# A change to a kernel

A Trainium2 kernel in raw Bass. Each change is traced through the code before it is run; then its result is given, and at the end why.

## The inputs

From the reference program:

~~~python
D_MODEL = 1024
BATCH = 1
SEQ = 1024
DEPTH = 1
CHUNK = 64
HEAD_DIM = 64
RWKV_HEADS = 8
D_RWKV = RWKV_HEADS * HEAD_DIM
SB_HEADS = 8
D_SB = SB_HEADS * HEAD_DIM
DECAY_LORA = 64
AAA_LORA = 64
GATE_LORA = 128
D_FF = 4 * D_MODEL
Q_BLOCK = 128
DEEPNORM_ALPHA = (2.0 * DEPTH) ** 0.25
DEEPNORM_BETA = (8.0 * DEPTH) ** -0.25
LN_EPS = 1e-5
ADALN_EPS = 1e-6
GN_EPS = 64e-5
RW_SIZES = (D_RWKV, D_RWKV, D_RWKV, DECAY_LORA, AAA_LORA, GATE_LORA)
REST_SIZES = (D_SB, D_SB, D_SB, D_MODEL, D_MODEL)
D_SHIFT = sum(RW_SIZES)
D_IN = D_SHIFT + sum(REST_SIZES)
kernel_name = 'rwkv7_stickbreaking_hybrid_deepnorm_adaln'
_drawn_inputs = setup_inputs
def setup_inputs(seed: int = 0) -> dict:
    key = jax.random.key(seed)
    ks = jax.random.split(key, 28)
    nrm = lambda i, shape, s: jax.random.normal(ks[i], shape, jnp.float32) * s
    L = DEPTH
    beta = DEEPNORM_BETA
    col_scale = jnp.concatenate([
        jnp.ones((2 * D_RWKV,), jnp.float32), jnp.full((D_RWKV,), beta, jnp.float32),
        jnp.ones((DECAY_LORA + AAA_LORA + GATE_LORA + 2 * D_SB,), jnp.float32),
        jnp.full((D_SB,), beta, jnp.float32), jnp.ones((2 * D_MODEL,), jnp.float32)])
    return {
        'x': nrm(0, (BATCH, SEQ, D_MODEL), 1.0),
        'c': nrm(1, (BATCH, D_MODEL), 1.0),
        'w_ada': nrm(2, (L, D_MODEL, 6 * D_MODEL), D_MODEL ** -0.5),
        'b_ada': nrm(3, (L, 6 * D_MODEL), 0.02),
        'w_in': nrm(4, (L, D_MODEL, D_IN), D_MODEL ** -0.5) * col_scale,
        'mu_shift': jax.random.uniform(ks[5], (L, D_SHIFT), jnp.float32),
        'rw_w0': jax.random.uniform(ks[6], (L, D_RWKV), jnp.float32, -6.0, 1.0),
        'rw_w2': nrm(7, (L, DECAY_LORA, D_RWKV), 0.1 * DECAY_LORA ** -0.5),
        'rw_a0': nrm(8, (L, D_RWKV), 0.5),
        'rw_a2': nrm(9, (L, AAA_LORA, D_RWKV), 0.5 * AAA_LORA ** -0.5),
        'rw_g2': nrm(10, (L, GATE_LORA, D_RWKV), GATE_LORA ** -0.5),
        'rw_kk': 0.85 + nrm(11, (L, D_RWKV), 0.05),
        'rw_ka': 1.0 + nrm(12, (L, D_RWKV), 0.05),
        'rw_rk': nrm(13, (L, RWKV_HEADS, HEAD_DIM), 0.1),
        'rw_gn_g': 1.0 + nrm(14, (L, D_RWKV), 0.05),
        'rw_gn_b': nrm(15, (L, D_RWKV), 0.02),
        'w_branch_a': nrm(16, (L, D_RWKV, D_MODEL), beta * D_RWKV ** -0.5),
        'w_branch_b': nrm(17, (L, D_SB, D_MODEL), beta * D_SB ** -0.5),
        'w_out': nrm(18, (L, D_MODEL, D_MODEL), beta * D_MODEL ** -0.5),
        'ln1_g': 1.0 + nrm(19, (L, D_MODEL), 0.05),
        'ln1_b': nrm(20, (L, D_MODEL), 0.02),
        'w_ff1': nrm(21, (L, D_MODEL, D_FF), beta * D_MODEL ** -0.5),
        'b_ff1': nrm(22, (L, D_FF), 0.02),
        'w_ff2': nrm(23, (L, D_FF, D_MODEL), beta * D_FF ** -0.5),
        'b_ff2': nrm(24, (L, D_MODEL), 0.02),
        'ln2_g': 1.0 + nrm(25, (L, D_MODEL), 0.05),
        'ln2_b': nrm(26, (L, D_MODEL), 0.02),
    }
def setup_inputs(seed=0):
    import zlib
    import numpy as np
    out = dict(_drawn_inputs(seed))
    spreads = {}
    factors = {'b_ada': 5.811,
     'rw_w2': 8.0,
     'rw_a0': 5.136,
     'rw_a2': 4.366,
     'rw_kk': 5.751,
     'rw_ka': 5.86,
     'rw_rk': 2.719,
     'rw_gn_g': 22.148,
     'rw_gn_b': 61.392,
     'ln1_b': 2.959,
     'b_ff1': 8.0,
     'b_ff2': 5.849,
     'ln2_b': 2.806}
    for name, (base, spread) in spreads.items():
        noise = np.random.default_rng([zlib.crc32(name.encode()), seed]).standard_normal(out[name].shape)
        drawn = base * np.exp(spread * noise) if base else spread * noise
        out[name] = __import__('jax').numpy.asarray(drawn.astype(out[name].dtype))
    for name, factor in factors.items():
        out[name] = (out[name] * factor).astype(out[name].dtype)
    return out
~~~

## The kernel

This version passes the check below. Parts that the changes do not touch are left out, as marked.

~~~python
from contextlib import ExitStack
import numpy as np
import concourse.bass as bass
from concourse import mybir
F32 = mybir.dt.float32
BF16 = mybir.dt.bfloat16
ALU = mybir.AluOpType
ACT = mybir.ActivationFunctionType
ds = bass.ds
P = 128
SEQ = 1024
D = 1024
KT = D // P
TT = SEQ // P
HALF = 512
DR = 512
PAIRS = DR // P
HD = 64
DFF = 4 * D
LORA_W, LORA_A, LORA_G = 64, 64, 128
D_SHIFT = 3 * DR + LORA_W + LORA_A + LORA_G
NSH = D_SHIFT // P
COL_Q, COL_K, COL_V = D_SHIFT, D_SHIFT + DR, D_SHIFT + 2 * DR
COL_GA, COL_GB = D_SHIFT + 3 * DR, D_SHIFT + 3 * DR + D
CH = 64
ALPHA = 2.0 ** 0.25
LN_EPS, ADALN_EPS, GN_EPS = 1e-5, 1e-6, 64e-5
DECAY = float(np.exp(-0.5))
EARLY_OUT = 4
ROWS = {}
_at = 0
for _name, _n in (("mu", NSH), ("w0", 8 * PAIRS), ("bff1", DFF // P), ("bada", 6 * KT)):
    ROWS[_name] = (_at, _n)
# ... lines 34 to 50 stand in the diff
    t[:, CT["misc"], 0] = i[:, 0] < HD
    t[:, CT["misc"], 1] = i[:, 0] >= HD
    t[:, CT["misc"], 2] = ADALN_EPS
# ... lines 54 to 59 stand in the diff
def credit(eng, sems):
    for s in sems:
        eng.sem_inc(s, 1)
class Turn:
    def __init__(self, p, dp, f, n):
# ... lines 65 to 87 left out
def weight_buffers(es, nc, tag, units):
    return [[es.enter_context(nc.sbuf_tensor(f"{tag}_{n}{u}", [P, KT, P], d)) for u in range(units)]
            for n, d in (("stage", F32), ("whi", BF16), ("wlo", BF16))]
def first_weights(nc, tag, buffers, source):
# ... lines 92 to 97 left out
    def split_hi(act, u):
        act.wait_ge(s_in[u], 16 * len(source(u, 0)))
        act.activation(hi[u][:], stage[u][:], ACT.Copy).then_inc(s_hi[u], 1)
# ... lines 101 to 106 left out
def split_stream(es, nc, tag, count, units, source, w_used, buffers=None):
# ... lines 108 to 112 left out
    def load_step(sp, i):
        col = i * P if isinstance(i, int) else sp.snap(i * P)
# ... lines 115 to 151 left out
ADA = {n: i * KT for i, n in enumerate(("sh1", "sc1", "g1", "sh2", "sc2", "g2"))}
ADA_PARTS = 6 * D // HALF
CPH = HALF // P
def phase_start(nc, g, a):
    with ExitStack() as es:
        sb = lambda n, s, d=F32: es.enter_context(nc.sbuf_tensor(n, s, d))
        psum = lambda n, w=HALF: es.enter_context(nc.psum_tensor(n, [P, w], F32))
        sem = lambda n: nc.alloc_semaphore(n)
        rows, crows = sb("rows", [P, P]), sb("crows", [KT, P])
# ... lines 161 to 181 left out
        NB = 4
# ... lines 183 to 232 left out
            pe.transpose(ps[0][:, 0:P], rows[:], g.tile("ident"))
# ... lines 234 to 244 left out
                    last = pe.transpose(h_ps[n % NB][:, j * P:(j + 1) * P], x[4 * h + j][:, kt * P:(kt + 1) * P], g.tile("ident"))
# ... lines 246 to 281 left out
        def _(act):
# ... lines 283 to 296 left out
            for n in range(NH):
# ... lines 298 to 303 left out
                act.activation(hf[n % NB][:], h_ps[n % NB], ACT.Identity, bias=g.ada[:, ADA["sh1"] + kt:ADA["sh1"] + kt + 1],
                               scale=g.ada[:, ADA["sc1"] + kt:ADA["sc1"] + kt + 1]).then_inc(s_hf, 1)
# ... lines 306 to 433 left out
def merge_source(a):
    w, wa, wb = (t[0].rearrange("(k p) n -> p k n", p=P) for t in (a["w_in"], a["w_branch_a"], a["w_branch_b"]))
# ... lines 436 to 443 left out
def phase_stick(nc, g, a):
    with ExitStack() as es:
        sem = lambda n: nc.alloc_semaphore(n)
        flat = lambda t: t.rearrange("p a n -> p (a n)")
# ... lines 448 to 451 left out
        o32, ahead = (es.enter_context(nc.sbuf_tensor(f"sb_{n}", [P, SEQ], F32)) for n in ("o32", "ahead"))
# ... lines 453 to 506 left out
            dve.tensor_copy(ahead[:, SEQ - P:SEQ], g.tile("ahead")).then_inc(s_zero, 1)
# ... lines 508 to 524 left out
        def _(pe):
# ... lines 526 to 542 left out
            def scores(n):
# ... lines 544 to 552 left out
                for b in range(0, nk, HALF):
                    b1 = min(nk, b + HALF)
                    for e in range(2):
                        rows = slice(HD * e, HD * e + HD)
# ... lines 557 to 568 left out
                                            g.tile("ident"))
# ... lines 570 to 606 left out
        def _(act):
# ... lines 608 to 634 left out
            def output(n):
# ... lines 636 to 639 left out
                act.activation(o32[:, i * P:(i + 1) * P], ops[:, n % 4 * P:(n % 4 + 1) * P], ACT.Copy).then_inc(s_o, 1)
                if i == LAST:
                    act.wait_ge(s_o, n + 1)
                    act.activation(g.c_hi[:, p + PAIRS, :], o32[:], ACT.Copy).then_inc(s_ohi, 1)
# ... lines 644 to 663 left out
def phase_recurrence(nc, g, a):
    with ExitStack() as es:
        sb = lambda n, s=(P, HALF): es.enter_context(nc.sbuf_tensor(f"rec_{n}", list(s), F32))
        bank = lambda n: es.enter_context(nc.psum_tensor(f"rw_{n}", [P, HALF], F32))
        NB, NT, NC, B = 8, 4, 8, 32
        TURNS = 2 * PAIRS
        wa_s, g_s = sb("wa_s"), sb("g_s")
        th, zgs = g.z[:, NSH - 2, :], g.z[:, NSH - 1, :]
        sg, av, cum, eN, kkr, tmp, k2 = (sb(n) for n in "sg av cum eN kkr tmp k2".split())
        eE, eI, w1, aN = sg, cum, sg, sb("aN")
        ar = [sb(f"ar{f}", (P, 2, HALF)) for f in range(2)]
        rk = [sb(f"rk{f}") for f in range(4)]
        wc = [sb(f"wc{f}", (P, NC)) for f in range(2)]
        bt, kt_, bh, kh = (sb(n) for n in "bt kt bh kh".split())
        kn, vn = (sb(n, (P, NT, P)) for n in "kn vn".split())
# ... lines 679 to 694 stand in the diff
        v_stage, v_hi, v_lo = value_weights(g)
        v = values(g)
        load_next, split_next, cut_next, _ = first_weights(nc, "sb", qk_buffers(g), qk_source(a))
        block = es.enter_context(nc.Block())
        c8 = lambda t: t[:].rearrange("p (c n) -> p c n", n=CH)
        q4 = lambda ps: ps[:].rearrange("p (j n) -> p j n", n=P)
        half4 = lambda ps, h: ps[:, h * 2 * P:(h + 1) * 2 * P].rearrange("p (j n) -> p j n", n=CH)
        flat = lambda t: t.rearrange("p b n -> p (b n)")
        at8 = ROWS["w0"][0]
        W0, A0, KK, KA, RK, GG, GB, OMKA = range(8)
        col = lambda t, n: g.cols[:, at8 + 8 * (t // 2) + n:at8 + 8 * (t // 2) + n + 1]
        tok = lambda t: slice(t % 2 * HALF, (t % 2 + 1) * HALF)
        zs = lambda off, t: g.z[:, off + t // 2, tok(t)]
        out_of = lambda c, t: c[:, t // 2, tok(t)]
        inside = lambda t: 0 <= t < TURNS
        def wait(eng, t, name, j=None):
            k = per_turn.get(name, 1)
            if t >= 0:
                eng.wait_ge(s[name], t * k + (k if j is None else j))
        @block.sync
        def _(sp):
            sp.dma_start(wa_s[0:LORA_W, :], a["rw_w2"][0]).then_inc(s["wa"], 16)
            sp.dma_start(wa_s[LORA_W:P, :], a["rw_a2"][0]).then_inc(s["wa"], 16)
            sp.dma_start(g_s[:], a["rw_g2"][0]).then_inc(s["gs"], 16)
            wait(sp, TURNS - 1, "rk")
            wait(sp, TURNS - 1, "RT")
# ... lines 721 to 724 left out
        def _(pool):
            def front(n):
                wait(pool, n, "cum")
                pool.tensor_tensor(sg[:], cum[:], sg[:], ALU.subtract).then_inc(s["cumE"], 1)
                wait(pool, n, "eN")
                wait(pool, n, "a")
                wait(pool, n - 1, "BT")
                pool.tensor_tensor(aN[:], av[:], eN[:], ALU.mult).then_inc(s["aN"], 1)
                wait(pool, n, "eE")
                wait(pool, n, "kkr")
                pool.tensor_tensor(w1[:], kkr[:], eE[:], ALU.mult).then_inc(s["w1"], 1)
                wait(pool, n, "eI")
                pool.tensor_tensor(ar[n % 2][:, 1, :], zs(0, n), eI[:], ALU.mult).then_inc(s["RT"], 1)
                wait(pool, n, "k2")
                wait(pool, n - 1, "M2")
                wait(pool, n - 1, "KhT")
                pool.tensor_tensor(kt_[:], k2[:], eN[:], ALU.mult).then_inc(s["KT"], 1)
# ... lines 742 to 758 left out
        def _(act):
            act.activation(th[0:LORA_W, :], th[0:LORA_W, :], ACT.Tanh).then_inc(s["th"], 1)
            act.activation(zgs, zgs, ACT.Sigmoid).then_inc(s["th"], 1)
            def keys(n):
                if not inside(n):
                    return
                wait(act, n - 1, "BT")
                wait(act, n - 1, "w1")
                act.activation(kkr[:], zs(4, n), ACT.Copy, scale=col(n, KK)).then_inc(s["kkr"], 1)
                wait(act, n - 1, "ss")
                act.activation(tmp[:], zs(4, n), ACT.Square, scale=col(n, KK)).then_inc(s["sq"], 1)
            def decay_rate(n):
                if not inside(n):
                    return
                wait(act, n - 1, "AT")
                wait(act, n, "lw")
                act.activation(sg[:], F[:], ACT.Sigmoid, bias=col(n, W0)).then_inc(s["sg"], 1)
            def learning_rate(n):
                if not inside(n):
                    return
# ... lines 779 to 785 stand in the diff
                wait(act, n - 1, "KT")
                wait(act, n, "cum")
                act.activation(eN[:], cum[:], ACT.Exp, scale=DECAY).then_inc(s["eN"], 1)
                wait(act, n, "cumE")
# ... lines 790 to 798 stand in the diff
            def state_maps(l):
# ... lines 800 to 807 stand in the diff
                if not inside(l):
                    return
                wait(act, l, "out")
                wait(act, l - 2, "var")
                for c2 in range(2):
                    act.activation(c8(ysb[l % 2])[:, c2::2, :], half4(HY[c2], 1), ACT.Copy).then_inc(s["ysb"], 1)
            def centred(l):
# ... lines 815 to 818 left out
                act.activation(yc[l % 2][:], TL[:], ACT.Copy).then_inc(s["yc"], 1)
            def squared(l):
# ... lines 821 to 823 left out
                act.activation(ysb[l % 2][:], TL[:], ACT.Square).then_inc(s["sqy"], 1)
            def deviation(l):
# ... lines 826 to 828 left out
                act.activation(ri[:], TL[:, 0:NB], ACT.Sqrt, bias=g.misc(4), scale=1.0 / HD).then_inc(s["sd"], 1)
            def high(ll):
                if not inside(ll):
                    return
                wait(act, ll, "y4")
                act.activation(out_of(g.c_hi, ll), yc[ll % 2][:], ACT.Copy).then_inc(s["yhi"], 1)
            def value_weight(kt):
                if kt == 0:
                    act.wait_ge(s["vw"], 16)
                act.activation(v_hi[:, kt, :], v_stage[:, kt, :], ACT.Copy).then_inc(s["vhi"], 1)
            def turn(t):
                f, n, l, ll, lll = t % 2, t + 1, t - 1, t - 2, t - 3
                wait(act, t, "M0")
# ... lines 842 to 872 stand in the diff
                if t == TURNS - 1:
                    for kt in range(KT):
                        value_weight(kt)
            act.wait_ge(s["th"], 2)
            decay_rate(0)
            keys(0)
            learning_rate(0)
# ... lines 880 to 883 left out
            def value(tt):
                act.wait_ge(s["vmm"], tt + 1)
                act.activation(v[tt // 4][:, :, tt % 4 * P:tt % 4 * P + P], (BAB + BCD)[tt % 4][:].rearrange("p (a n) -> p a n", n=P),
                               ACT.Copy).then_inc(s["vout"], 1)
# ... lines 888 to 904 left out
            high(end)
            split_next(act, 0)
            value(6)
            split_next(act, 1)
            value(7)
        @block.vector
# ... lines 911 to 919 stand in the diff
                if not inside(n):
                    return
                wait(dve, n, "sg")
                wait(dve, n - 1, "RT")
                dve.tensor_tensor_scan(cum[:], g.reset[:], sg[:], 0.0, ALU.mult, ALU.add).then_inc(s["cum"], 1)
            def keys(n):
                if not inside(n):
                    return
                wait(dve, n, "a")
                wait(dve, n - 1, "KT")
                dve.tensor_scalar(k2[:], av[:], col(n, KA), col(n, OMKA), ALU.mult, ALU.add).then_inc(s["t"], 1)
                wait(dve, n, "t")
                dve.tensor_tensor(k2[:], k2[:], zs(4, n), ALU.mult).then_inc(s["k2"], 1)
            def norms(n):
                if not inside(n):
                    return
                wait(dve, n, "ss")
                wait(dve, n - 1, "bc")
                dve.tensor_scalar(rn[:], F[:, 0:NB], 1e-24, None, ALU.max).then_inc(s["ssm"], 1)
                wait(dve, n, "ssm")
                dve.reciprocal(rn[:], rn[:]).then_inc(s["rn"], 1)
            def writes(n):
                if not inside(n):
                    return
                wait(dve, n, "aN")
                wait(dve, n - 1, "M0")
                wait(dve, n - 1, "BhT")
                dve.tensor_tensor(bt[:], kkr[:], aN[:], ALU.mult).then_inc(s["BT"], 1)
            def ends(n):
                if not inside(n):
                    return
                wait(dve, n, "eI")
                wait(dve, n - 2, "S")
                dve.tensor_copy(wc[n % 2][:], eI[:, CH - 1::CH]).then_inc(s["wc"], 1)
                wait(dve, n, "k2")
                dve.scalar_tensor_tensor(rk[n % 4][:], zs(0, n), col(n, RK), k2[:], ALU.mult, ALU.mult).then_inc(s["rk"], 1)
            def reads(n):
                if not inside(n):
                    return
                wait(dve, n, "bc")
                wait(dve, n, "w1")
                dve.scalar_tensor_tensor(ar[n % 2][:, 0, :], w1[:], -1.0, F[:], ALU.mult, ALU.mult).then_inc(s["AT"], 1)
            over_chunks = lambda t: wc[t % 2][:].unsqueeze(2).to_broadcast([P, NC, CH])
            def write_hats(t):
                wait(dve, t, "wc")
                wait(dve, t, "BT")
                wait(dve, t - 1, "bnT")
                dve.tensor_tensor(c8(bh), c8(bt), over_chunks(t), ALU.mult).then_inc(s["BhT"], 1)
            def key_hats(t):
                wait(dve, t, "KT")
                wait(dve, t - 1, "knT")
                dve.tensor_tensor(c8(kh), c8(kt_), over_chunks(t), ALU.mult).then_inc(s["KhT"], 1)
# ... lines 972 to 980 left out
            def state(l, c):
                if not inside(l):
                    return
                wait(dve, l, "ch", c + 1)
                if c == 0:
# ... lines 986 to 1000 stand in the diff
                wait(dve, l, "bo")
                dve.tensor_tensor(rk[l % 4][:], TL[:], zs(8, l), ALU.mult).then_inc(s["bv"], 1)
            def inverse_deviation(l):
                if not inside(l):
# ... lines 1005 to 1007 left out
            def normalised(ll):
                if not inside(ll):
                    return
                wait(dve, ll, "rb")
                wait(dve, ll, "yc")
                dve.tensor_tensor(yc[ll % 2][:], yc[ll % 2][:], TL[:], ALU.mult).then_inc(s["y1"], 1)
            def gained(ll):
                if not inside(ll):
                    return
                wait(dve, ll, "y1")
                dve.tensor_scalar(yc[ll % 2][:], yc[ll % 2][:], col(ll, GG), col(ll, GB), ALU.mult, ALU.add).then_inc(s["y2"], 1)
            def added(ll):
                if not inside(ll):
                    return
                wait(dve, ll, "y2")
                wait(dve, ll, "bv")
                dve.tensor_tensor(yc[ll % 2][:], yc[ll % 2][:], rk[ll % 4][:], ALU.add).then_inc(s["y3"], 1)
            def gated(ll):
                if not inside(ll):
                    return
                wait(dve, ll, "y3")
# ... lines 1029 to 1044 stand in the diff
                                  ALU.mult).then_inc(s["M2e"], 1)
# ... lines 1046 to 1088 stand in the diff
                wait(dve, t, "X21")
# ... lines 1090 to 1095 stand in the diff
                dve.tensor_copy(flat(PQ[:, 0:4, :]), BA[:]).then_inc(s["PQd"], 1)
            cumulate(0)
            keys(0)
            norms(0)
            writes(0)
            ends(0)
            reads(0)
# ... lines 1103 to 1109 stand in the diff
            state(end, 0)
            gained(end - 2)
            added(end - 2)
            gated(end - 2)
            for c in range(1, 3):
                state(end, c)
            bonus(end - 1)
            for c in range(3, 7):
                state(end, c)
# ... lines 1119 to 1123 left out
            gated(end - 1)
            bonus(end)
            inverse_deviation(end)
            normalised(end)
            gained(end)
            added(end)
            gated(end)
# ... lines 1131 to 1157 stand in the diff
            def spread(dst, small, done):
                for j in range(NT):
                    for e in range(2):
                        last = pe.matmul(dst[heads[e], j * P:(j + 1) * P], small[:, 2 * j + e:2 * j + e + 1].to_broadcast([P, HD]), ident,
                                         start=True, stop=True)
                last.then_inc(s[done], 1)
            def norms(n):
                if not inside(n):
                    return
                wait(pe, n, "rn")
                spread(F, rn, "bc")
            def chain(l, c):
                if not inside(l):
                    return
                if c == 0:
                    wait(pe, l, "S0")
                    wait(pe, l, "ge")
                    wait(pe, l, "HY")
                else:
                    wait(pe, l, "S", c)
                for e in range(2):
                    last = pe.matmul(HY[c % 2][heads[e], c // 2 * HD:(c // 2 + 1) * HD], gt[heads[e], c, :], st[heads[e], c, :], start=False, stop=True,
                                     skip_group_check=True)
                last.then_inc(s["ch"], 1)
            def outputs(l):
# ... lines 1183 to 1185 left out
                wait(pe, l, "ze")
                for c in range(NC):
                    at = (4 + c // 2) * CH
                    for e in range(2):
                        last = pe.matmul(HY[c % 2][heads[e], at:at + CH], st[heads[e], c, :], zt[heads[e], c * CH:(c + 1) * CH], start=False, stop=True,
                                         skip_group_check=True)
                last.then_inc(s["out"], 1)
            def centre(l):
                if not inside(l):
                    return
                wait(pe, l, "ysb")
                wait(pe, l, "bv")
                pe.matmul(TL[:], g.tile("cent"), ysb[l % 2][:], start=True, stop=True).then_inc(s["cen"], 1)
# ... lines 1199 to 1211 left out
            def gate(ll):
                if not inside(ll):
                    return
                pe.wait_ge(s["gs"], 16)
                wait(pe, ll, "y1")
                pe.matmul(TL[:], g_s[:, ll // 2 * P:(ll // 2 + 1) * P], zgs[:, tok(ll)], start=True, stop=True).then_inc(s["gm"], 1)
            def bonus(l):
                if not inside(l):
                    return
                wait(pe, l, "rk")
                wait(pe, l - 1, "y4")
                pe.matmul(TL[:], bones, rk[l % 4][:], start=True, stop=True).then_inc(s["bo"], 1)
# ... lines 1224 to 1234 left out
            def state_terms(l):
                if not inside(l):
                    return
                wait(pe, l - 1, "ysb")
# ... lines 1239 to 1248 left out
            def answer_terms(l):
# ... lines 1250 to 1257 left out
                for j in range(NT):
                    at = (4 + j) * CH
                    for e in range(2):
                        for c2 in range(2):
                            last = pe.matmul(HY[c2][heads[e], at:at + CH], PQ[rows2[c2], 4 * e + j, HD:P], W[l % 2][rows2[c2], 4 * e + j, 0, :],
                                             start=False, stop=False, skip_group_check=True)
                last.then_inc(s["HY"], 1)
            def natural(t, name, src, ps):
                for j in range(NT):
                    last = pe.transpose(ps[:, j * P:(j + 1) * P], src[:, j * P:(j + 1) * P], ident)
                last.then_inc(s[name + "T"], 1)
# ... lines 1269 to 1288 stand in the diff
                for name in ("BT", "AT", "RT"):
                    wait(pe, t, name)
                wait(pe, l, "PQa")
                wait(pe, l, "PQd")
                for j in range(NT):
                    for c2 in range(2):
                        at = (2 * j + c2) * CH
                        for e in range(2):
                            pe.matmul(BAB[e][rows2[c2], (4 + j) * CH:(5 + j) * CH], bt[heads[e], at:at + CH], ar[f][heads[e], 1, at:at + CH],
                                      start=True, stop=True)
                for j in range(NT):
                    for q in range(4):
                        at, h = (2 * j + q // 2) * CH, q % 2
                        for e in range(2):
                            reads = ar[f][heads[e], 0, at:at + CH].rearrange("p (x n) -> p x n", x=2)
                            if h:
                                reads = ar[f][heads[e], 0, at + B:at + CH].unsqueeze(1).to_broadcast([HD, 2, B])
                            last = pe.matmul(BAB[e][quads[q], j * CH:(j + 1) * CH].rearrange("p (x n) -> p x n", x=2),
                                             bt[heads[e], at + h * B:at + h * B + B], reads, start=True, stop=True)
# ... lines 1308 to 1329 stand in the diff
                        for e in range(2):
# ... lines 1331 to 1373 stand in the diff
                last.then_inc(s["T12"], 1)
                wait(pe, t, "bne")
                for e, j, b in blocks:
                    for c2 in range(2):
                        last = pe.matmul(BA[rows2[c2], b * HD:(b + 1) * HD], mk[f][rows2[c2], b, 0, :], vn[rows2[c2], j, heads[e]], start=True, stop=True)
# ... lines 1379 to 1381 left out
                for name in ("TTm", "T12e", "ane", "mve"):
                    wait(pe, t, name)
                for e in range(2):
                    for j in range(NT):
                        b = 4 * e + j
                        for c2 in range(2):
                            last = pe.matmul(BAB[e][rows2[c2], j * P:(j + 1) * P], T64[rows2[c2], b, :], rhs[rows2[c2], b, :], start=True, stop=True)
# ... lines 1389 to 1396 stand in the diff
                turn(t)
            end = TURNS - 1
            queries_maps(end)
            state_terms(end)
            answer_terms(end)
            steps = {1 + c: [lambda c=c: chain(end, c)] for c in range(NC)}
            steps[0] = [lambda: deviations(end - 2)]
            steps[1] += [lambda: gate(end - 2)]
# ... lines 1405 to 1415 left out
            for tt in range(TT):
                if tt == 2:
                    wait(pe, end, "ze")
                    wait(pe, end, "ge")
# ... lines 1420 to 1429 left out
def phase_merge(nc, g, a):
    with ExitStack() as es:
        sb = lambda n, s, d=F32: es.enter_context(nc.sbuf_tensor(f"mg_{n}", s, d))
# ... lines 1433 to 1436 left out
        ps = [es.enter_context(nc.psum_tensor(f"mg_ps{u}", [P, SEQ], F32)) for u in range(4)]
# ... lines 1438 to 1508 left out
def gate_rows(es, nc, g):
    diag = [es.enter_context(nc.sbuf_tensor(f"gr_diag{u}", [P, CPH, P], F32)) for u in range(2)]
    ps = [es.enter_context(nc.psum_tensor(f"gr_ps{u}", [P, HALF], F32)) for u in range(2)]
# ... lines 1512 to 1518 left out
            dve.tensor_tensor(diag[x % 2][:], g.tile("ident").unsqueeze(1).to_broadcast([P, CPH, P]),
                              g.ada[:, at:at + CPH].unsqueeze(2).to_broadcast([P, CPH, P]), ALU.mult).then_inc(s_diag, 1)
# ... lines 1521 to 1537 left out
def phase_out(nc, g, a):
    with ExitStack() as es:
        sb = lambda n, s=(P, D), d=F32: es.enter_context(nc.sbuf_tensor(f"ou_{n}", list(s), d))
# ... lines 1541 to 1551 left out
        diagonals, spread, store, (s_row, rows) = gate_rows(es, nc, g)
        block = es.enter_context(nc.Block())
        whi, wlo = g.c_hi, g.c_lo
        w1 = a["w_ff1"][0].rearrange("(k p) n -> p k n", p=P)
        load_next, split_next, cut_next, next_ready = first_weights(nc, "ff1", ff_buffers(g), lambda u, i: [(slice(0, KT), w1[:, :, u * P:(u + 1) * P])])
        row = lambda t: t.p * (2 * P) + (2 * t.dp + t.f) * P
        tok = lambda t: ds(row(t), P)
        tile = lambda t: g.x1[:, ds(t.p * 2 + (2 * t.dp + t.f), 1), :].rearrange("p a n -> p (a n)")
        def wait(eng, t, name, k=1, j=None):
            if t is not None:
                eng.wait_ge(s[name], t.count(k, k if j is None else j))
# ... lines 1563 to 1578 left out
        def _(act):
# ... lines 1580 to 1582 left out
            def piece(t):
# ... lines 1584 to 1587 left out
                for kt in range(KT):
                    act.activation(hf[:, kt, :], turned[:, kt * P:(kt + 1) * P], ACT.Identity,
                                   bias=g.ada[:, ADA["sh2"] + kt:ADA["sh2"] + kt + 1],
                                   scale=g.ada[:, ADA["sc2"] + kt:ADA["sc2"] + kt + 1]).then_inc(s["hf"], 1)
# ... lines 1592 to 1629 left out
        def _(dve):
# ... lines 1631 to 1642 left out
            def scale(t, x):
# ... lines 1644 to 1672 left out
                dve.tensor_tensor(y[t.f][:], y[t.f][:], vec[:, 1, :], ALU.add).then_inc(s["bias"], 1)
# ... lines 1674 to 1694 left out
                    last = pe.transpose(turned[:, kt * P:(kt + 1) * P], yn[t.f][:, kt * P:(kt + 1) * P], g.tile("ident"))
# ... lines 1696 to 1719 left out
def ff_weights(nc, g, a):
    ff = Net()
    w1 = a["w_ff1"][0].rearrange("(k p) n -> p k n", p=P)
# ... lines 1723 to 1736 left out
def phase_mlp(nc, g, a, out):
    with ExitStack() as es:
        sb = lambda n, s, d=F32: es.enter_context(nc.sbuf_tensor(f"ff_{n}", s, d))
# ... lines 1740 to 1914 left out
def setup(nc, es):
    g = Net()
    sb = lambda n, s, d=F32: es.enter_context(nc.sbuf_tensor(n, s, d))
    g.const = sb("const", [P, len(CT), P])
    g.tile = lambda n: g.const[:, CT[n], :]
    g.misc = lambda n: g.const[:, CT["misc"], n:n + 1]
# ... lines 1921 to 1930 left out
def build(nc, a, out):
    with ExitStack() as es:
# ... lines 1933 to 1939 left out
        with ExitStack() as both:
# ... lines 1941 to 1947 left out
            g.ps = [es.enter_context(nc.psum_tensor(f"tokens_ps{u}", [P, D], F32)) for u in range(2)]
# ... lines 1949 to 1966 left out
~~~

## The check

Each version is built for the chip and then run in the instruction-level simulator with its race detector on. The run must end, and the outputs must be finite and agree with the reference within bounds. A version can fail by a data race, a semaphore race, a deadlock, NaN or inf, wrong values, a read of memory that it has not written, or a refusal by the build. The simulator fills memory that was never written with NaN and refuses most reads of bytes that still belong to an earlier tile.

## Change 1, to the kernel above

~~~diff
--- before.py
+++ after.py
@@ -34,17 +34,16 @@
     _at += _n
 ROWS["c"] = (P, KT)
 PAIR_ROWS = ("w0", "a0", "kk", "ka", "rk", "gng", "gnb")
-CT = {n: i for i, n in enumerate(("ident", "causal", "small", "small2", "bones", "cent", "ahead", "misc"))}
+CT = {n: i for i, n in enumerate(("ident", "causal", "small", "levels", "bones", "cent", "ahead", "misc"))}
 def constants():
     i, j = np.meshgrid(np.arange(P), np.arange(P), indexing="ij")
     t = np.zeros((P, len(CT), P), np.float32)
     t[:, CT["ident"]] = i == j
     t[:, CT["causal"]] = np.where(j < CH, i % CH < j % CH, i % CH <= j % CH)
     row, col, which = i % 32, j % 32, j // 32
-    lower = lambda s: (row // (2 * s) == col // (2 * s)) & (row % (2 * s) >= s) & (col % (2 * s) < s)
-    t[:, CT["small"]] = np.select([which == 0, which == 1, which == 2, which == 3],
-                                  [(row // 2 == col // 2) & (row < col), lower(2), lower(4), lower(8)])
-    t[:, CT["small2"]] = np.select([which == 0, which == 1], [lower(16), row == col], 0)
+    upper = lambda s: (row // (2 * s) == col // (2 * s)) & (row % (2 * s) < s) & (col % (2 * s) >= s)
+    t[:, CT["small"]] = np.select([which == 0, which == 1], [upper(1), row == col], 0)
+    t[:, CT["levels"]] = np.select([which == k for k in range(4)], [upper(2 << k) for k in range(4)])
     t[:, CT["bones"]] = i // HD == j // HD
     t[:, CT["cent"]] = (i == j) - (i // HD == j // HD) / np.float32(HD)
     t[:, CT["ahead"]] = j >= i
@@ -54,6 +53,7 @@
     t[:, CT["misc"], 3] = LN_EPS
     t[:, CT["misc"], 4] = GN_EPS
     t[:, CT["misc"], 5] = i[:, 0] % CH < CH // 2
+    t[:, CT["misc"], 6] = i[:, 0] % CH >= CH // 2
     reset = np.ones((P, HALF), np.float32)
     reset[:, ::CH] = 0
     return t, reset
@@ -679,16 +679,16 @@
         rn, ri = (sb(n, (P, NB)) for n in "rn ri".split())
         W, mk = ([c[:, at:at + 2, :].rearrange("p a n -> p (a n)").bitcast(F32).rearrange("p (b x n) -> p b x n", x=2, n=CH)
                   for at in (PAIRS, PAIRS + 2)] for c in (g.c_hi, g.c_lo))
-        NTs, tt0 = sb("NTs", (P, NB, 2 * B)), sb("tt0", (P, NB, B))
+        NTx, NTm = sb("NTx", (P, NB, B)), sb("NTm", (P, NB, 4, B))
         X, TTs, Ts, T64 = sb("X", (P, NB, B)), sb("TT", (P, NB, B)), sb("T", (P, NB, B)), sb("T64", (P, NB, CH))
         rhs, PQ = sb("rhs", (P, NB, P)), sb("PQ", (P, NB, P))
         gt, st = sb("gt", (P, NC, HD)), sb("st", (P, NC + 1, HD))
         zt, ysb, yc = sb("zt"), [sb(f"ysb{f}") for f in range(2)], [sb(f"yc{f}") for f in range(2)]
         BA, BB, BC, BD, F, TL, HY0, HY1 = (bank(n) for n in "main0 main1 inv invx front tail state0 state1".split())
         BAB, BCD, HY = (BA, BB), (BC, BD), (HY0, HY1)
-        per_turn = {"pp": 2, "M1e": 2, "NTe": 2, "M2e": 2, "ze": 2, "ge": 2, "ysb": 2, "PQ": 2, "TTe": 5, "Te": 5, "X": 4, "Xe": 4, "TX": 4,
+        per_turn = {"pp": 2, "M1e": 2, "NTe": 2, "NTm": 2, "M2e": 2, "TTm": 2, "T12e": 2, "ze": 2, "ge": 2, "ysb": 2, "PQ": 2, "TTe": 4, "Te": 5, "X": 4, "Xe": 4, "TX": 4,
                     "ch": NC, "S": NC}
-        names = ("wa gs th kkr sq lw sg la a cum cumE eN eE eI t k2 aN ss ssm rn bc w1 AT RT BT KT wc rk BhT KhT M0 pp TT0 M1e NTe init TTe Te "
+        names = ("wa gs th kkr sq lw sg la a cum cumE eN eE eI t k2 aN ss ssm rn bc w1 AT RT BT KT wc rk BhT KhT M0 pp TT0 M1e NTe NTm TTe Te "
                  "M2 M2e X Xe TX X21 X21e TTm T12 T12e vnT vne knT kne bnT bne anT ane mv mve PQ PQa PQd ZG ze ge HY S0 ch S out ysb cen yc sqy "
                  "var sd ri rb y1 y2 bo bv gm y3 y4 yhi ylo vw vhi vlo vmm vout").split()
         s = {n: nc.alloc_semaphore(f"rws_{n}") for n in names}
@@ -779,7 +779,7 @@
                 wait(act, n - 1, "k2")
                 wait(act, n - 1, "aN")
                 wait(act, n, "la")
-                act.activation(av[:], F[:], ACT.Sigmoid, bias=col(n, A0)).then_inc(s["a"], 1)
+                act.activation(av[:], BC[:], ACT.Sigmoid, bias=col(n, A0)).then_inc(s["a"], 1)
             def decays(n):
                 if not inside(n):
                     return
@@ -790,9 +790,9 @@
                 act.activation(eE[:], sg[:], ACT.Exp, scale=-DECAY).then_inc(s["eE"], 1)
                 wait(act, n, "eN")
                 act.activation(eI[:], cum[:], ACT.Exp, scale=-DECAY).then_inc(s["eI"], 1)
-            def inverse(t, k):
-                wait(act, t, *(("TX", k) if k else ("init",)))
-                act.activation(flat(TTs[:]), BC[:, 0:2 * P], ACT.Copy).then_inc(s["TTe"], 1)
+            def correction(t, k):
+                wait(act, t, "X", k + 1)
+                act.activation(flat(X[:]), BD[:, 0:2 * P], ACT.Copy).then_inc(s["Xe"], 1)
             def natural(t, name, dst, ps):
                 wait(act, t, name + "T")
                 act.activation(dst, ps, ACT.Copy).then_inc(s[name + "e"], 1)
@@ -800,8 +800,8 @@
                 if not inside(l):
                     return
                 wait(act, l, "ZG")
-                for c2 in (1, 0):
-                    if c2 == 0:
+                for c2 in range(2):
+                    if c2:
                         wait(act, l, "ze", 1)
                     act.activation(gt[:, c2::2, :], q4(BCD[c2])[:, :, HD:P], ACT.Copy).then_inc(s["ge"], 1)
             def answers(l):
@@ -842,31 +842,32 @@
                 for e in (1, 0):
                     if e == 0:
                         wait(act, t, "pp", 1)
-                    act.activation(flat(NTs[:, 4 * e:4 * e + 4, :]), BAB[e][:, 0:2 * P], ACT.Copy).then_inc(s["NTe"], 1)
+                    act.activation(NTx[:, 4 * e:4 * e + 4, :], half4(BAB[e], 0)[:, :, B:CH], ACT.Copy).then_inc(s["NTe"], 1)
                 state_maps(l)
                 deviation(lll)
-                inverse(t, 0)
+                correction(t, 0)
                 decay_rate(n)
+                learning_rate(n)
+                correction(t, 1)
                 keys(n)
-                inverse(t, 1)
-                learning_rate(n)
-                inverse(t, 2)
+                natural(t, "vn", flat(vn[:]), BA[:])
+                correction(t, 2)
                 decays(n)
-                inverse(t, 3)
-                natural(t, "vn", flat(vn[:]), BA[:])
                 natural(t, "kn", flat(kn[:]), BB[:])
-                high(lll)
-                inverse(t, 4)
+                correction(t, 3)
+                natural(t, "bn", W[f][:, :, 1, :].rearrange("p (e j) n -> p j e n", e=2), q4(BA).rearrange("p j (e n) -> p j e n", e=2))
+                natural(t, "an", rhs[:, :, 0:HD].rearrange("p (e j) n -> p j e n", e=2), q4(BB).rearrange("p j (e n) -> p j e n", e=2))
                 wait(act, t, "TTe")
                 act.activation(T64[:, :, 0:B], TTs[:], ACT.Copy, scale=g.misc(5)).then_inc(s["TTm"], 1)
-                natural(t, "bn", W[f][:, :, 1, :].rearrange("p (e j) n -> p j e n", e=2), q4(BA).rearrange("p j (e n) -> p j e n", e=2))
-                natural(t, "an", rhs[:, :, 0:HD].rearrange("p (e j) n -> p j e n", e=2), q4(BB).rearrange("p j (e n) -> p j e n", e=2))
+                act.activation(T64[:, :, B:CH], TTs[:], ACT.Copy, scale=g.misc(6)).then_inc(s["TTm"], 1)
                 centred(ll)
                 wait(act, t, "T12")
-                act.activation(T64[:, :, B:CH], BC[:, 0:2 * P].rearrange("p (b n) -> p b n", n=B), ACT.Copy).then_inc(s["T12e"], 1)
+                wait(act, t, "TTm")
+                act.activation(T64[0:B, :, B:CH], BC[0:B, 0:2 * P].rearrange("p (b n) -> p b n", n=B), ACT.Copy).then_inc(s["T12e"], 1)
                 wait(act, t, "mv")
                 act.activation(rhs[:, :, HD:P], BA[:].rearrange("p (b n) -> p b n", n=HD), ACT.Copy).then_inc(s["mve"], 1)
                 squared(ll)
+                high(lll)
                 answers(l)
                 wait(act, t, "PQ", 2)
                 act.activation(flat(PQ[:, 4:8, :]), BB[:], ACT.Copy).then_inc(s["PQa"], 1)
@@ -911,9 +912,8 @@
         def _(dve):
             small = lambda x: g.tile("small")[:, x * B:(x + 1) * B]
             over = lambda m, k: m.unsqueeze(1).to_broadcast([P, k, m.shape[-1]])
-            sum32 = lambda x: g.tile("small2")[:, x * B:(x + 1) * B]
-            m16, eye = sum32(0), sum32(1)
-            levels = (small(1), small(2), small(3), m16)
+            eye = small(1)
+            levels = g.const[:, CT["levels"], :].rearrange("p (k n) -> p k n", n=B).unsqueeze(1).to_broadcast([P, NT, 4, B])
             strict, incl = (g.tile("causal")[:, x * CH:(x + 1) * CH] for x in range(2))
             causal = g.tile("causal").rearrange("p (x n) -> p x n", n=CH).unsqueeze(1).to_broadcast([P, NT, 2, CH])
             def cumulate(n):
@@ -986,15 +986,14 @@
                     wait(dve, l, "S0")
                 dve.scalar_tensor_tensor(st[:, c + 1, :], st[:, c, :], wc[l % 2][:, c:c + 1], HY[c % 2][:, c // 2 * HD:(c // 2 + 1) * HD],
                                          ALU.mult, ALU.add).then_inc(s["S"], 1)
-            def queries(l):
+            def queries(l, c2):
                 if not inside(l):
                     return
                 wait(dve, l, "ZG")
-                for c2 in range(2):
-                    if c2:
-                        wait(dve, l, "ge", 1)
-                    dve.tensor_tensor(c8(zt)[:, c2::2, :], q4(BCD[c2])[:, :, 0:HD], ar[l % 2][:, 1, :].rearrange("p (c n) -> p c n", n=CH)[:, c2::2, :],
-                                      ALU.add).then_inc(s["ze"], 1)
+                if c2 == 0:
+                    wait(dve, l, "ge", 1)
+                dve.tensor_tensor(c8(zt)[:, c2::2, :], q4(BCD[c2])[:, :, 0:HD], ar[l % 2][:, 1, :].rearrange("p (c n) -> p c n", n=CH)[:, c2::2, :],
+                                  ALU.add).then_inc(s["ze"], 1)
             def bonus(l):
                 if not inside(l):
                     return
@@ -1029,16 +1028,11 @@
                 wait(dve, ll, "gm")
                 dve.tensor_tensor(yc[ll % 2][:], yc[ll % 2][:], TL[:], ALU.mult).then_inc(s["y4"], 1)
             def inverse(t, k):
-                if k == 0:
-                    wait(dve, t, "init")
-                    dve.tensor_copy(flat(Ts[:]), BD[:, 2 * P:4 * P]).then_inc(s["Te"], 1)
-                else:
-                    wait(dve, t, "TX", k)
-                    wait(dve, t, "Te", k)
-                    dve.tensor_tensor(flat(Ts[:]), BD[:, 2 * P:4 * P], flat(Ts[:]), ALU.add).then_inc(s["Te"], 1)
-            def correction(t, k):
-                wait(dve, t, "X", k + 1)
-                dve.tensor_tensor(X[:], BD[:, 0:2 * P].rearrange("p (b n) -> p b n", n=B), over(levels[k], NB), ALU.mult).then_inc(s["Xe"], 1)
+                wait(dve, t, "TX", k + 1)
+                wait(dve, t, "Te", k + 1)
+                dve.tensor_tensor(flat(Ts[:]), BD[:, 2 * P:4 * P], flat(Ts[:]), ALU.add).then_inc(s["Te"], 1)
+                wait(dve, t, "Te", k + 2)
+                dve.transpose(flat(TTs[:]), flat(Ts[:])).then_inc(s["TTe"], 1)
             def reads_of_keys(t, e):
                 wait(dve, t, "M2")
                 dve.tensor_tensor(mk[t % 2][:, 4 * e:4 * e + 4, :, :], BAB[e][:].rearrange("p (j x n) -> p j x n", x=2, n=CH), causal,
@@ -1046,43 +1040,45 @@
             def turn(t):
                 f, n, l, ll, lll = t % 2, t + 1, t - 1, t - 2, t - 3
                 wait(dve, t, "M0")
+                wait(dve, l, "TTm")
                 for e in range(2):
                     if e:
                         wait(dve, t, "NTe", 1)
-                    dve.tensor_tensor(tt0[:, 4 * e:4 * e + 4, :], half4(BAB[e], 0)[:, :, 0:B], over(small(0), NT), ALU.mult).then_inc(s["pp"], 1)
+                    dve.tensor_tensor(TTs[:, 4 * e:4 * e + 4, :], half4(BAB[e], 0)[:, :, 0:B], over(small(0), NT), ALU.mult).then_inc(s["pp"], 1)
                 wait(dve, t, "pp")
-                dve.tensor_tensor(tt0[:], tt0[:], over(eye, NB), ALU.add).then_inc(s["TT0"], 1)
-                queries(l)
+                dve.tensor_tensor(TTs[:], TTs[:], over(eye, NB), ALU.add).then_inc(s["TT0"], 1)
+                wait(dve, t, "TT0")
+                dve.transpose(flat(Ts[:]), flat(TTs[:])).then_inc(s["Te"], 1)
+                queries(l, 1)
                 wait(dve, t, "NTe")
+                for e in range(2):
+                    dve.tensor_tensor(NTm[:, 4 * e:4 * e + 4, :, :], half4(BAB[e], 0)[:, :, 0:B].unsqueeze(2).to_broadcast([P, NT, 4, B]), levels,
+                                      ALU.mult).then_inc(s["NTm"], 1)
+                queries(l, 0)
                 for e in range(2):
                     dve.tensor_tensor(W[f][:, 4 * e:4 * e + 4, 0, :], half4(BAB[e], 1), over(incl, NT), ALU.mult).then_inc(s["M1e"], 1)
                 inverse_deviation(lll)
                 state0(l)
+                write_hats(t)
                 inverse(t, 0)
-                write_hats(t)
-                correction(t, 0)
                 reads_of_keys(t, 0)
                 reads_of_keys(t, 1)
-                inverse(t, 1)
                 state(l, 0)
                 key_hats(t)
-                correction(t, 1)
                 state(l, 1)
+                normalised(lll)
+                inverse(t, 1)
+                state(l, 2)
                 cumulate(n)
-                inverse(t, 2)
-                state(l, 2)
-                normalised(lll)
-                correction(t, 2)
-                state(l, 3)
                 gained(lll)
                 added(lll)
+                state(l, 3)
+                inverse(t, 2)
+                gated(lll)
+                state(l, 4)
+                keys(n)
+                state(l, 5)
                 inverse(t, 3)
-                state(l, 4)
-                gated(lll)
-                correction(t, 3)
-                state(l, 5)
-                keys(n)
-                inverse(t, 4)
                 state(l, 6)
                 bonus(ll)
                 norms(n)
@@ -1090,6 +1086,9 @@
                 dve.tensor_copy(flat(X[:]), BD[:, 0:2 * P]).then_inc(s["X21e"], 1)
                 state(l, 7)
                 writes(n)
+                wait(dve, t, "T12")
+                wait(dve, t, "TTm")
+                dve.tensor_copy(T64[CH:CH + B, :, B:CH], BC[CH:CH + B, 0:2 * P].rearrange("p (b n) -> p b n", n=B)).then_inc(s["T12e"], 1)
                 ends(n)
                 reads(n)
                 wait(dve, t, "PQ", 1)
@@ -1103,7 +1102,8 @@
             for t in range(TURNS):
                 turn(t)
             end = TURNS - 1
-            queries(end)
+            queries(end, 1)
+            queries(end, 0)
             state0(end)
             inverse_deviation(end - 2)
             normalised(end - 2)
@@ -1131,27 +1131,24 @@
         @block.tensor
         def _(pe):
             ident, bones = g.tile("ident"), g.tile("bones")
-            eye = lambda rows: g.tile("small2")[rows, B:2 * B]
             quads = [slice(B * q, B * q + B) for q in range(4)]
             rows2 = [slice(CH * c2, CH * c2 + CH) for c2 in range(2)]
             heads = rows2
             blocks = [(e, j, 4 * e + j) for j in range(NT) for e in range(2)]
-            def decay_logits(n):
+            def logits(n):
                 if not inside(n):
                     return
                 pe.wait_ge(s["wa"], 32)
                 wait(pe, n - 1, "AT")
+                wait(pe, n - 2, "ze")
+                wait(pe, n - 2, "ge")
                 pe.matmul(F[:], wa_s[0:LORA_W, n // 2 * P:(n // 2 + 1) * P], th[0:LORA_W, tok(n)], start=True, stop=True).then_inc(s["lw"], 1)
-            def rate_logits(n):
-                if not inside(n):
-                    return
-                wait(pe, n, "sg")
-                pe.matmul(F[:], wa_s[LORA_W:P, n // 2 * P:(n // 2 + 1) * P], th[LORA_W:P, tok(n)], start=True, stop=True).then_inc(s["la"], 1)
+                pe.matmul(BC[:], wa_s[LORA_W:P, n // 2 * P:(n // 2 + 1) * P], th[LORA_W:P, tok(n)], start=True, stop=True).then_inc(s["la"], 1)
             def squares(n):
                 if not inside(n):
                     return
                 wait(pe, n, "sq")
-                wait(pe, n, "a")
+                wait(pe, n, "sg")
                 for j in range(NT):
                     last = pe.matmul(F[:, 2 * j:2 * j + 2], tmp[:, j * P:(j + 1) * P], g.const[:, CT["misc"], 0:2], start=True, stop=True)
                 last.then_inc(s["ss"], 1)
@@ -1269,20 +1266,20 @@
             def correction(t, k):
                 wait(pe, t, "Te", k + 1)
                 if k == 0:
-                    wait(pe, t, "NTe")
+                    wait(pe, t, "NTm")
+                    wait(pe, t - 1, "ze", 1)
+                    wait(pe, t - 1, "ge")
                 for e, j, b in blocks:
                     for q in quads:
-                        last = pe.matmul(BD[q, b * B:(b + 1) * B], NTs[q, b, 0:B], Ts[q, b, :], start=True, stop=True)
+                        last = pe.matmul(BD[q, b * B:(b + 1) * B], NTm[q, b, k, :], Ts[q, b, :], start=True, stop=True)
                 last.then_inc(s["X"], 1)
             def corrected(t, k):
-                wait(pe, t, "TTe", k + 1)
                 wait(pe, t, "Xe", k + 1)
+                if k:
+                    wait(pe, t, "TTe", k)
                 for e, j, b in blocks:
                     for q in quads:
-                        pe.matmul(BD[q, (NB + b) * B:(NB + b + 1) * B], TTs[q, b, :], X[q, b, :], start=True, stop=True)
-                for e, j, b in blocks:
-                    for q in quads:
-                        last = pe.matmul(BC[q, b * B:(b + 1) * B], X[q, b, :], TTs[q, b, :], start=False, stop=True, skip_group_check=True)
+                        last = pe.matmul(BD[q, (NB + b) * B:(NB + b + 1) * B], TTs[q, b, :], X[q, b, :], start=True, stop=True)
                 last.then_inc(s["TX"], 1)
             def turn(t):
                 f, n, l, ll, lll = t % 2, t + 1, t - 1, t - 2, t - 3
@@ -1308,22 +1305,13 @@
                 last.then_inc(s["M0"], 1)
                 queries_maps(l)
                 state_terms(l)
-                wait(pe, t, "TT0")
-                wait(pe, l, "ze")
-                wait(pe, l, "ge")
-                for q in quads:
-                    pe.matmul(BC[q, 0:2 * P], eye(q), flat(tt0[q, :, :]), start=True, stop=True)
-                for e, j, b in blocks:
-                    for q in quads:
-                        last = pe.matmul(BD[q, (NB + b) * B:(NB + b + 1) * B], tt0[q, b, :], eye(q), start=True, stop=True)
-                last.then_inc(s["init"], 1)
                 answer_terms(l)
-                decay_logits(n)
                 correction(t, 0)
+                logits(n)
+                corrected(t, 0)
                 wait(pe, t, "KT")
-                wait(pe, t, "pp")
-                wait(pe, t, "M1e")
-                wait(pe, t, "NTe")
+                for name in ("pp", "M1e", "NTe"):
+                    wait(pe, t, name)
                 for j in range(NT):
                     for c2 in range(2):
                         at = (2 * j + c2) * CH
@@ -1331,43 +1319,43 @@
                             last = pe.matmul(BAB[e][rows2[c2], j * P:(j + 1) * P].rearrange("p (x n) -> p x n", x=2), kt_[heads[e], at:at + CH],
                                              ar[f][heads[e], :, at:at + CH], start=True, stop=True)
                 last.then_inc(s["M2"], 1)
-                corrected(t, 0)
                 chain(l, 0)
+                correction(t, 1)
                 deviations(lll)
-                correction(t, 1)
                 chain(l, 1)
-                rate_logits(n)
                 corrected(t, 1)
-                chain(l, 2)
-                gate(lll)
-                correction(t, 2)
-                chain(l, 3)
                 wait(pe, t, "M2e")
                 natural(t, "vn", zs(8, t), BA)
+                chain(l, 2)
+                correction(t, 2)
+                gate(lll)
+                chain(l, 3)
+                corrected(t, 2)
                 wait(pe, t, "KhT")
                 natural(t, "kn", kh, BB)
-                corrected(t, 2)
                 chain(l, 4)
+                correction(t, 3)
                 squares(n)
-                correction(t, 3)
-                chain(l, 5)
-                bonus(ll)
-                corrected(t, 3)
-                chain(l, 6)
                 wait(pe, t, "BhT")
                 wait(pe, t, "vne")
                 natural(t, "bn", bh, BA)
+                chain(l, 5)
+                corrected(t, 3)
+                bonus(ll)
                 wait(pe, t, "kne")
                 natural(t, "an", ar[f][:, 0, :], BB)
+                chain(l, 6)
                 wait(pe, t, "Te")
                 for e, j, b in blocks:
                     for q in (0, 2):
-                        last = pe.matmul(BD[quads[q + 1], b * B:(b + 1) * B], NTs[quads[q], b, B:2 * B], Ts[quads[q], b, :], start=True, stop=True)
+                        last = pe.matmul(BD[quads[q + 1], b * B:(b + 1) * B], NTx[quads[q], b, :], Ts[quads[q], b, :], start=True, stop=True)
                 last.then_inc(s["X21"], 1)
                 chain(l, 7)
                 centre(ll)
                 wait(pe, t, "X21e")
                 wait(pe, t, "TTe")
+                if inside(n):
+                    wait(pe, n, "a")
                 for e, j, b in blocks:
                     for q in (1, 3):
                         last = pe.matmul(BC[quads[q - 1], b * B:(b + 1) * B], X[quads[q], b, :], TTs[quads[q], b, :], start=True, stop=True)
@@ -1389,8 +1377,7 @@
                     last.then_inc(s["PQ"], 1)
                 variance(ll)
             pe.wait_ge(s["th"], 2)
-            decay_logits(0)
-            rate_logits(0)
+            logits(0)
             squares(0)
             norms(0)
             for t in range(TURNS):
~~~

### Trace

1. Hunks, in order.
   - Constants: `small2` becomes `levels` (four `upper` masks); `small` holds `upper(1)` and the identity; misc column 6 is added.
   - Buffers: `NTs`, `tt0` out; `NTx`, `NTm` in. `per_turn`: NTm 2, TTm 2, T12e 2, TTe 4. `init` goes.
   - ACT: `av` reads BC; `correction` copies BD to X; `state_maps` order flips; `NTx`; T64 is built in three writes; `high` moves.
   - DVE: `queries(l, c2)`; `inverse` adds and then transposes; TTs is built directly; NTm; a T64 copy on partitions 64..95.
   - PE: `logits` writes F and BC; `correction` uses NTm; `corrected` loses its BC half; the init block goes; T12 waits on `a`.

2. Algebra. The M0 block holds N^T in columns 0:32 of each 64. Before, X was (N·T) masked by `lower(s)`. Now X = (N masked)·T, through `NTm[q, b, k, :]` masked by `upper(2 << k)`, s = 2, 4, 8, 16. T is block diagonal with blocks of s at that level, so the two agree. `corrected` gives TTs^T·X = T·X, and Ts grows by it. TTs, formerly accumulated in BC, is now the transpose of Ts. The first step `upper(1)` plus identity equals the old mask.

3. `dve.transpose(flat(TTs), flat(Ts))`: [128, 256] fp32, SBUF to SBUF. The Trainium skill states that the Vector engine transposes independent 32×32 blocks, with both dims multiples of 32. Ts is read as 32×32 blocks per quadrant and b, exactly what this needs.

4. Counts, turn t. Te: the first transpose gives 1, the four adds give 2..5. TTe: 1..4. `correction(t,k)` waits Te k+1 (1..4); X21 waits for 5. `corrected(t,k)` waits Xe k+1 and, for k>0, TTe k. For k=0, is TTs complete? X 1 needs Te 1, the transpose that follows `wait(dve, t, "TT0")`; it is. `inverse(t,k)` waits TX k+1 before writing Ts, so PE has finished reading Ts and TTs. The same-engine read-after-write is covered by Te k+2.

5. TTs across turns. Last readers in turn l: ACT T64 copies and PE T12. The DVE write waits M0(t), which follows T12(l) in PE completion order, and `wait(dve, l, "TTm")`, now 2 per turn. Both readers are covered. NTx and NTm are rewritten after M0(t) as well, past X21(l) and the corrections of l. X: each ACT write follows X k+1 from PE; the DVE write follows X21, and `T12` waits X21e.

6. Bank BD. `queries_maps(l)` fills BC and BD. DVE `queries(l,1)` reads BD (ze 1) while ACT reads BC (ge 1); ACT then reads BD after ze 1 (ge 2), DVE reads BC after ge 1 (ze 2). `correction(t,0)` waits ze 1 and ge 2: both BD readers are done. Afterwards ACT reads X between X and Xe, DVE reads the upper half between TX and Te, and PE writes only after each. X21 waits Te 5. No overlap in BD.

7. Bank BC. `logits(n)` waits `n - 2` = l for ze 2 and ge 2. Could `a(n-1)` still be reading BC? It waits AT(n-1), which needs w1; pool waits on `a` before aN, ahead of w1 on the same queue, so the sigmoid had finished. T12 writes BC after `a(n)`. In the last turn n is outside, so neither `logits` nor `a` guards ze 2. The full `M1e` wait before M2 covers it: DVE issues M1e after `queries(l,0)` on its FIFO queue, with the TX and Te chain behind as well. BC is next written after T12e, which PE awaits in full.

8. T12e: ACT copies BC[0:32], DVE copies BC[64:96], possibly at once. Is this a bank collision? The Trainium skill reports that different quadrants of one bank run clean, and that the rule is per bank × quadrant. These are quadrants 0 and 2. T64 writes are disjoint, each after TTm 2. Two engines increment T12e, but the only wait printed is for 2(t+1), and the increments of t+1 need PE past that wait.

9. T64 content. Columns 0:32 keep rows below 32 of each 64 (misc 5), columns 32:64 keep rows at or above 32 (misc 6), then T12 overwrites rows 0:32 and 64:96. The quads match T12's output `quads[q - 1]` for q = 1, 3; all 256 columns are written first. Nothing unwritten is read; the old init product is not needed.

10. F: `squares` formerly waited `a`, since the rate logits lay in F. Now F holds only the decay logits, read by `sg`, and the new wait is `sg`. `logits(n)` waits AT(n-1), the last F reader.

11. Deadlock, a middle turn. DVE: pp, TT0, Te 1, queries(l,1), NTm, queries(l,0), M1e. ACT: NTe, ge 1, ge 2 after ze 1, then Xe 1. PE: ZG, X 1, logits, TX 1, M2, chain 0. Then PE X 2, chain 1 (S 1), TX 2, vnT after M2e, chain 2 (S 2). DVE has normalised before `inverse(t,1)`, and `gate` needs y1, so it is met. cumulate(n) sits before `inverse(t,2)`; ACT `decays` follows Xe 3, so TX 3 does not await it. kn, X 4, then Xe 4 after `decays` and kne; TX 4 follows. X21e precedes `writes(n)`, whose aN needs only `a`, eN and BT. T12 needs `a(n)`, issued early. DVE's `T12e` copy needs TTm, which needs bnT and anT, both earlier on PE. T12e precedes `reads(n)`, so bc cannot block it. No cycle appears.

12. `high(lll)` moves later, past `squared(ll)`. Pool's consumer is left out; in both versions `high` follows `decays(n)`, which already needs cumE from pool. y4(lll) is met by then. The yc slot of lll has the other parity from ll.

13. M2 overwrites BA and BB: NTm was awaited in `correction(t,0)`, and pp, M1e, NTe are awaited beside it. vn waits M2e in full.

14. Tail: `queries(end,1)` then `queries(end,0)` match the flipped `state_maps`. Values wait ze and ge at tt == 2.

15. Space: 3072 bytes per partition go, 5120 come; growth 2 KiB, and the total cannot be formed. The NTm operands are 4-D like those of the `causal` product already built, with one PSUM input. No printed line still uses `small2`, `init` or `tt0`.

16. No fault is found. The riskiest access is the simultaneous ACT and DVE read of BC after T12, closed by the quadrants 0 and 2; next is BC's sharing by the rate logits, closed by `wait(pe, n, "a")`. The forecast is a pass.

Verdict before the run: it passes the check (chance of passing: 76 in 100).

### Result

The version passed the check. It also gave the right result on a Trainium2 chip.

## Why change 1 passed

A near version failed with a data race:

~~~text
RaceCondition: Single-core race (core 0)
WRITE(rec_T64) without proper synchronization with prior op WRITE(rec_T64) which is Activation instruction #89, but this WRITE is only synchronized with Activation instructions through #85.
Prior Instruction I-1108 : ACT Activation out=[dt.float32@rec_T64_set+32:[[512, 128], [64, 8], [1, 32]]] in=[dt.float32@rec_TT_set:[[256, 128], [1, 256]], 0, dt.float32@const_set+902:[[1024, 128], [1, 1]], 0] func=ActivationFunctionType.Copy  update:S[rws_TTm]++1
[cut]
~~~

From that version to this one:

~~~diff
--- before.py
+++ after.py
@@ -863,4 +863,5 @@
                 centred(ll)
                 wait(act, t, "T12")
+                wait(act, t, "TTm")
                 act.activation(T64[0:B, :, B:CH], BC[0:B, 0:2 * P].rearrange("p (b n) -> p b n", n=B), ACT.Copy).then_inc(s["T12e"], 1)
                 wait(act, t, "mv")
~~~

The tightest place is `T64`. The change fills columns `B:CH` on all partitions with `act.activation(T64[:, :, B:CH], TTs[:], ACT.Copy, scale=g.misc(6))`, and later ACT overwrites partitions `0:B` of those columns from BC. These two writes overlap on one engine. `wait(act, t, "T12")` does not order them: PE's T12 waits on `X21e`, `TTe` and `a`, none of which follows the misc(6) copy. The added `wait(act, t, "TTm")` does, because `TTm` counts 2 per turn and the second count is that copy's completion.

The near version lacks only that line. Its message names the prior write as I-1108, an ACT Copy into `rec_T64_set+32` that updates `rws_TTm`, Activation instruction #89, while the later write is synchronised only through #85. The later write is not named; likely it is the `T12e` copy. DVE's copy into `T64[CH:CH + B, :, B:CH]` has its own `TTm` wait.

The deciding rule comes from the message: on ACT, an overlapping write needs a wait that covers the earlier write's completion, or an explicit drain. The Trainium skill measures same-engine read-after-write hazards, but not this ACT write-after-write. The near version on a chip: not run.

The trace in hindsight. The forecast was right. Step 8 decided it with "each after TTm 2", and step 9 states the overwrite, "then T12 overwrites rows 0:32 and 64:96". Neither asks whether two ACT writes need a wait between them, and step 16 ranks the BC reads as riskiest instead.

Recounted: 3072 bytes per partition out, 5120 in; `Te` reaches 5 and `TTe` 4. "T64 writes are disjoint" in step 8 holds for the two `T12e` copies it discusses.

Step 12 rests partly on the left-out Pool consumer of `high`. The pass settles, for the checker, the BC sharing, the two-quadrant read, the deadlock walk and the untotalled space; the chip run gave the right result as well.

To carry over. When a change fills a whole tile and a later instruction on the same engine (PE aside) overwrites part of it, check for a wait that covers the fill's completion, or an explicit drain; a wait on the other input's producer need not cover it.
